# A change to a kernel

A Trainium2 kernel in raw Bass. Each change is traced through the code before it is run; then its result is given, and at the end why.

## The inputs

From the reference program:

~~~python
D_MODEL = 2048
BATCH = 1
SEQ = 256
DEPTH = 2
DEC_BATCH = 8
DEC_SEQ = 8
PAST_LEN = 2048
PAGE_SIZE = 128
MIX_WIDTH = D_MODEL
SB_HEAD_DIM = 64
SB_WIDTH = MIX_WIDTH // 4
SB_HEADS = SB_WIDTH // SB_HEAD_DIM
SB_BLOCK = 128
SB_BIAS_NEAR = -4.0
SB_BIAS_FAR = -10.0
SSD_HEAD_DIM = 64
SSD_WIDTH = MIX_WIDTH // 2
SSD_HEADS = SSD_WIDTH // SSD_HEAD_DIM
SSD_GROUPS = 2
SSD_STATE = 128
SSD_CONV = 4
SSD_CHUNK = 128
SSD_CONV_DIM = SSD_WIDTH + 2 * SSD_GROUPS * SSD_STATE
POOL_WIDTH = MIX_WIDTH - SB_WIDTH - SSD_WIDTH
POOL_WINDOWS = (2, 4, 8, 16)
POOL_GROUPS = len(POOL_WINDOWS)
POOL_GROUP_DIM = POOL_WIDTH // POOL_GROUPS
POOL_HIST = max(POOL_WINDOWS) - 1
D_FF = ((8 * D_MODEL // 3 + 255) // 256) * 256
FFN_CONV = 3
RMS_EPS = 1e-6
SPLITS = (SB_WIDTH, 2 * SB_WIDTH, 3 * SB_WIDTH,
          3 * SB_WIDTH + SSD_WIDTH,
          3 * SB_WIDTH + SSD_WIDTH + SSD_CONV_DIM,
          3 * SB_WIDTH + SSD_WIDTH + SSD_CONV_DIM + SSD_HEADS)
~~~

The reference program's inputs, by name, type and shape:

~~~text
x_prompt: float32 [1, 256, 2048]
x_sample: float32 [8, 8, 2048]
cache_k: float32 [2, 160, 128, 8, 64]
cache_v: float32 [2, 160, 128, 8, 64]
page_table: int32 [8, 16]
state_ssm: float32 [2, 8, 16, 64, 128]
state_ssm_conv: float32 [2, 8, 3, 1536]
state_pool: float32 [2, 8, 15, 512]
state_ffn_conv: float32 [2, 8, 2, 5632]
norm1: float32 [2, 2048]
w_in: float32 [2, 2048, 4624]
sb_bias: float32 [2, 8]
ssd_conv_w: float32 [2, 4, 1536]
ssd_conv_b: float32 [2, 1536]
dt_bias: float32 [2, 16]
a_log: float32 [2, 16]
d_skip: float32 [2, 16]
ssd_norm: float32 [2, 1024]
pool_w: float32 [2, 4, 128, 128]
pool_scale: float32 [2, 512]
w_out: float32 [2, 2048, 2048]
norm2: float32 [2, 2048]
w_gate: float32 [2, 2048, 5632]
w_up: float32 [2, 2048, 5632]
ffn_conv_w: float32 [2, 3, 5632]
ffn_conv_b: float32 [2, 5632]
w_down: float32 [2, 5632, 2048]
final_norm: float32 [2048]
~~~

## The kernel

This version passes the check below. Parts that the changes do not touch are left out, as marked.

~~~python
import concourse.bass as bass
from concourse import mybir
from collections import namedtuple
from contextlib import ExitStack
from itertools import count
F32 = mybir.dt.float32
F32R = mybir.dt.float32r
I32 = mybir.dt.int32
ALU = mybir.AluOpType
ACT = mybir.ActivationFunctionType
AX = mybir.AxisListType
ds = bass.ds
P = 128
D = 2048
DEPTH = 2
SEQ = 256
NB = 8
NT = 8
PAST = 2048
PAGE = 128
PAGES = PAST // PAGE
SAMP = NB * NT
TOK = SEQ + SAMP
KT = D // P
SBW = 512
SBH = 8
SBT = SBW // P
# ... lines 28 to 44 left out
DTC = 3 * SBW + SSW + CVD
XPC = DTC + SSH
ZC = 3 * SBW
# ... lines 48 to 58 left out
CHUNKS = 4 * PAIRS
CPAGES = 4
RING = 8
# ... lines 62 to 73 left out
       41: ("b", 2), 42: ("x", 2, 0), 43: ("x", 2, 1), 44: ("cum", 2),
       46: ("c", 2, 0), 47: ("c", 2, 1), 48: ("c", 2, 2), 49: ("c", 2, 3),
       51: ("y", 2, 0), 52: ("sum", 0), 53: ("y", 2, 1), 54: ("y", 2, 2), 55: ("T", 0, 0), 56: ("y", 2, 3),
       57: ("T", 0, 1), 59: ("Y", 0), 60: ("N", 0, 0), 61: ("N", 0, 1), 64: ("T", 1, 0), 66: ("T", 1, 1)}
for _i in range(2, NB):
    _s = 70 + 6 * (_i - 2)
    MIX.update({_s: ("T", _i, 0), _s + 1: ("Y", _i - 1), _s + 2: ("T", _i, 1), _s + 3: ("N", _i - 1, 0),
                _s + 4: ("N", _i - 1, 1)})
MIX.update({107: ("Y", 7), 108: ("N", 7, 0), 109: ("N", 7, 1), 112: ("sum", 1)})
SLOT = {step: slot for slot, step in MIX.items()}
assert len(SLOT) == len(MIX)
MIX_BANKS = (3, 7)
USE = {step: (i % 2, i // 2) for i, (slot, step) in enumerate(sorted(MIX.items()))}
USES = tuple(sum(b == bank for b, _ in USE.values()) for bank in range(2))
C_N1, C_N2, C_CW, C_CB, C_SN, C_PS = 0, 16, 32, 80, 92, 100
C_FW, C_FB, NPAR = 104, 236, 280
K_ID, K_GE, K_LE, K_ONE, K_NEG, K_SLE, K_SONE, K_SNEG, K_CNT, K_SEQ, K_HEAD, K_TOK, NCON = (
    0, 128, 256, 384, 512, 896, 960, 1024, 1088, 1152, 1160, 1162, 1194)
Views = namedtuple("Views", "hh hl qkv q k v z v_tok hbuf za prow plrow crow k_tok rn an kT wz lq zn rz wq o_rows y y_lo"
                            " y_hi out0 xw s_seq snew seg cs csS cbm ptailP bm sel p1 p2 pdiff fh fl")
def build(nc, a, o):
    with ExitStack() as ctx:
        at = [16512]
        def sb_at(name, shape, dt, offset):
            return nc.alloc_sbuf_tensor_at(name, shape, dt, offset=offset)
        def size(shape):
            n = 4
            for s in shape[1:]:
                n *= s
            return n
        def sb(name, shape, dt=F32):
            off = at[0]
            at[0] += (size(shape) + 31) // 32 * 32
# ... lines 107 to 112 stand in the diff
        hl_at = at[0]
        hl = sb("hl", [P, KT, TOK], F32R)
        ah_at = at[0]
        ah = sb("ah", [P, KT, TOK], F32R)
        al_at = at[0]
        al = sb("al", [P, KT, TOK], F32R)
        raw_at = at[0]
        raw = sb("raw", [P, 4, 8, 256])
        w_at = at[0]
        wh = sb("wh", [P, 2, 8, 256], F32R)
        wl = sb("wl", [P, 2, 8, 256], F32R)
        con = sb("con", [P, NCON])
        tok_m = sb("tok_m", [P, SBT, 2, NT])
        neg_m = sb("neg_m", [P, PAIRS * SAMP])
        head_m = sb("head_m", [P, 2])
        hot_m = sb("hot_m", [P, SBH])
        eights = sb("eights", [P, 2, 16])
        places = sb("places", [P, 4, NT])
        par = sb("par", [P, NPAR])
        hbias = sb("hbias", [P, SBH])
        hot = sb("hot", [P, SBH])
        hb = sb("hb", [P, 1])
        dskip = sb("dskip", [P, SST])
        skips = sb("skips", [P, SSH])
        dtb = sb("dtb", [SSH, 2])
        cend = sb("cend", [SSH, 10])
        ext_at = at[0]
        ext = sb("ext", [P, 2, SEQ + CVK - 1 + NB * (NT + CVK - 1)])
        rstd = sb("rstd", [P, TOK])
        hist_at = at[0]
        hist_c = sb("hist_c", [P, CVT, 24])
        tail_c = sb("tail_c", [P, CVT, 27])
        wdt_at = at[0]
        wdt_raw = sb("wdt_raw", [P, KT, SSH])
        wdt_hi = sb("wdt_hi", [P, KT, SSH], F32R)
        wdt_lo = sb("wdt_lo", [P, KT, SSH], F32R)
        dtT = sb("dtT", [SSH, 2, TOK])
        pages = sb("pages", [1, NB * PAGES], I32)
        xc_at = at[0]
        xc = sb("xc", [P, CVT, TOK])
        xp_at = at[0]
        XPL = SEQ + PH + NB * (NT + PH)
        xp = sb("xp", [P, PLT, XPL])
        assert at[0] <= nc.sbuf_usable_end, at[0]
        wnT = sb_at("wnT", [SAMP, PAIRS, P], F32, wdt_at)
# ... lines 158 to 164 stand in the diff
        xtok = sb_at("xtok", [P, SSW + NG * NS], F32, raw_at + 24576)
        seg3 = sb_at("seg3", [P, 4, P], F32, raw_at + 29696)
        tk = sb_at("tk", [P, 8, SSH], F32, raw_at + 31744)
        dec = sb_at("dec", [P, SST, 10], F32, raw_at + 32256)
        sT = sb_at("sT", [P, 2, SSW], F32, w_at + 24576)
        s1T = sT[:, 0, :]
        snat = sT[:, 1, :].rearrange("p (j n) -> p j n", j=SST)
        s_seq1 = sb_at("s_seq1", [P, SST, NS], F32, xc_at)
        s_seq2 = sb_at("s_seq2", [P, SST, NS], F32, xc_at + 4096)
        ctail = sb_at("ctail", [27, CVD], F32, w_at + 24576)
        pool_lo = sb_at("pool_lo", [P, PLT, TOK], F32R, xp_at)
        poolw = sb_at("poolw", [P, PLT, P], F32, hist_at)
        ptmp = sb_at("ptmp", [P, PLT, NB * PH], F32, ext_at)
        ptail = sb_at("ptail", [P, POOLW], F32, ext_at + 1920)
        hist_f = sb_at("hist_f", [P, FT, 16], F32, xc_at)
        frow = sb_at("frow", [112, FF // 4], F32, xc_at + 2816)
        tail_f = sb_at("tail_f", [P, FT, 32], F32, xc_at + 2816)
        gc = sb_at("gc", [P, 2, TOK], F32, xc_at + 8448)
        ftail = [sb_at(f"ftail{i}", [P, 16, 32], F32, at_) for i, at_ in enumerate((xc_at + 11008, xc_at + 13056, xp_at + 5120))]
        sums = [sb_at("sums0", [P, 4, TOK], F32, xp_at), sb_at("sums1", [P, 4, TOK], F32, wdt_at)]
        o_l0 = sb_at("o_l0", [P, 8, 256], F32R, raw_at + 24576)
        def layer_views(l):
            r1, r2 = ((hh_at, ah_at), (ah_at, hh_at))[l % 2]
            def at_(name, shape, offset, dt=F32):
                return sb_at(f"{name}_{l}", shape, dt, offset)
            hi, lo = ((hh, hl), (ah, al))[l % 2]
            qkv = at_("qkv", [P, 3 * SBT, TOK], r2)
            return Views(
                hh=hi, hl=lo, qkv=qkv, q=qkv[:, 0:SBT, :], k=qkv[:, SBT:2 * SBT, :], v=qkv[:, 2 * SBT:3 * SBT, :],
                z=at_("z", [P, SST, TOK], r2 + 15360),
                v_tok=at_("v_tok", [P, 3, SBW], r2 + 25600),
                hbuf=at_("hbuf", [P, 4, 384], r2 + 31744),
                za=at_("za", [P, 2, 384], r2 + 37888),
# ... lines 198 to 200 left out
                k_tok=at_("k_tok", [P, 3, SBW], r1 + 5120),
# ... lines 202 to 234 left out
        xin = [[sb_at(f"xin{c}{h}", [P, D // 2], F32, ah_at + at_) for h, at_ in enumerate(pair)]
               for c, pair in enumerate(((0, 20480), (4096, 24576), (8192, 28672)))]
        tok_sq = sb_at("tok_sq", [P, 4, 2], F32, xp_at)
        tok_sum = sb_at("tok_sum", [P, 4], F32, xp_at + 32)
        on_diag = sb_at("on_diag", [P, 3, P], F32, xp_at + 64)
        out_at = (ah_at, hh_at)[(DEPTH - 1) % 2]
        xout = sb_at("xout", [P, 3, D], F32, out_at)
        grow = sb_at("grow", [P, D], F32, out_at + 24576)
        last_sq = sb_at("last_sq", [P, 2, TOK], F32, out_at + 32768)
        tok_root = sb_at("tok_root", [P, 4], F32, out_at + 35328)
        ps = [ctx.enter_context(nc.psum_tensor(f"ps{i}", [P, 512], F32)) for i in range(8)]
        ident = con[:, K_ID:K_ID + P]
        tri_ge = con[:, K_GE:K_GE + P]
        tri_le = con[:, K_LE:K_LE + P]
        ones = con[:, K_ONE:K_ONE + P]
        at_stage = {n: sem(f"{n}_at_stage") for n in ("pe", "act", "dve", "pool")}
        raw_loaded = [sem(f"raw_loaded{i}") for i in range(4)]
        hi_done, lo_done, unit_done, group_out = sem("hi_done"), sem("lo_done"), sem("unit_done"), sem("group_out")
        conv_done, silu_done, part_ready = sem("conv_done"), sem("silu_done"), sem("part_ready")
        con_loaded = sem("con_loaded")
        ident_loaded, pages_loaded, x_loaded = sem("ident_loaded"), sem("pages_loaded"), [sem("x_loaded0"), sem("x_loaded1")]
        x_T, x_out, x_squares, diag_ready = (sem("x_T"), {"act": sem("x_out_act"), "dve": sem("x_out_dve")},
                                             sem("x_squares"), sem("diag_ready"))
        grow_loaded, last_T, last_out, last_squares = (sem("grow_loaded"), sem("last_T"), sem("last_out"),
                                                       sem("last_squares"))
        last_sum, last_mean, last_root, last_scale, last_stored = (sem("last_sum"), sem("last_mean"), sem("last_root"),
                                                                   sem("last_scale"), sem("last_stored"))
        scaled_out = {"act": sem("scaled_act"), "dve": sem("scaled_dve")}
        wdt_loaded = sem("wdt_loaded")
        par_loaded, rows_loaded, rows_T, par_out = sem("par_loaded"), sem("rows_loaded"), sem("rows_T"), sem("par_out")
        frow_loaded, frow_T = sem("frow_loaded"), sem("frow_T")
        h_hi, h_lo, squares, sq_sum, mean_sq, root = (sem("h_hi"), sem("h_lo"), sem("squares"), sem("sq_sum"),
                                                      sem("mean_sq"), sem("root"))
        wdt_split, wdt_ready, dt_mm, dt_rows = sem("wdt_split"), sem("wdt_ready"), sem("dt_mm"), sem("dt_rows")
        wz_zero = sem("wz_zero")
        k_tok_T, k_tok_out, v_tok_T, v_tok_out = sem("k_tok_T"), sem("k_tok_out"), sem("v_tok_T"), sem("v_tok_out")
        kv_stored, q_ready = sem("kv_stored"), sem("q_ready")
        z_mm, z_out, z_log, z_sp, s_mm, z_arg, z_w = (
# ... lines 273 to 279 stand in the diff
        n_mm, n_in, n_log, n_arg, n_w, n_T, n_out = (sem("n_mm"), sem("n_in"), sem("n_log"), sem("n_arg"), sem("n_w"),
                                                     sem("n_T"), sem("n_out"))
        q_mm, q_abs, q_log, q_arg, q_w, w_T, w_out = (sem("q_mm"), sem("q_abs"), sem("q_log"), sem("q_arg"), sem("q_w"),
                                                      sem("w_T"), sem("w_out"))
        p_masked, p_fold, p_high, p_low = sem("p_masked"), sem("p_fold"), sem("p_high"), sem("p_low")
        dt_abs, dt_log, cend_sum, cend_exp = sem("dt_abs"), sem("dt_log"), sem("cend_sum"), sem("cend_exp")
        sel_loaded, poolw_loaded = sem("sel_loaded"), sem("poolw_loaded")
        mix_mm, mix_read = [sem(f"mix_mm{i}") for i in range(2)], [sem(f"mix_read{i}") for i in range(2)]
        blk_exp, blk_xw, c_min, c_exp, c_w = sem("blk_exp"), sem("blk_xw"), sem("c_min"), sem("c_exp"), sem("c_w")
        ptail_in, p_diff, p_hi = sem("ptail_in"), sem("p_diff"), sem("p_hi")
        y_sq, y_sq_s, y_ms, y_root, y_normed, y_high = (
            sem("y_sq"), sem("y_sq_s"), sem("y_ms"), sem("y_root"), sem("y_normed"), sem("y_high"))
        s_loaded, s_stored = [sem(f"s_loaded{i}") for i in range(4)], [sem(f"s_stored{i}") for i in range(4)]
        s_decayed, s_bm, snew_stored = sem("s_decayed"), sem("s_bm"), sem("snew_stored")
        conv_stored = sem("conv_stored")
        tail_stored, ftail_turned = sem("tail_stored"), sem("ftail_turned")
        passed, pool_step = sem("passed"), sem("pool_step")
        block = ctx.enter_context(nc.Block())
        def alone(eng):
            eng.sem_inc(passed, 1)
        def meet(eng, me, stage):
            eng.drain().then_inc(at_stage[me], 1)
            for other in at_stage:
                if other != me:
                    eng.wait_ge(at_stage[other], stage)
        def stage(l, m):
            return l * MEETS + m
        def summed(eng, l, b, g):
            eng.wait_ge(group_out, (l * BODIES + b) * 2 + (g + 3))
        def body_steps(eng, l, b, n):
            eng.wait_ge(unit_done, (l * BODIES + b) * 8 + (n + 4))
        def body_done(eng, l, b):
            eng.wait_ge(unit_done, (l * BODIES + b) * 8 + 12)
# ... lines 313 to 339 left out
        @block.sync
        def _(sync):
            def unit(l, body, s, w, row, rows, col):
                sync.wait_ge(lo_done, (l * BODIES + body) * 8 + (2 * s + 2))
                alone(sync)
                sync.dma_start(raw[:, s, 0:rows, :],
                               w.rearrange("l (k p) n -> l p k n", p=P)[l, :, row:row + rows, ds(col, 256)]
                               ).then_inc(raw_loaded[s], 16)
            def body(l, b, w, row, rows, col0, col1, w1=None):
                for s in range(4):
                    unit(l, b, s, w if s < 2 or w1 is None else w1, row + (s % 2) * rows, rows,
                         col0 if s < 2 else col1)
            def x_in(h):
                cols = slice(h * (D // 2), (h + 1) * (D // 2))
                for c in range(2):
                    sync.dma_start(xin[c][h][:], a["x_prompt"][0, c * P:(c + 1) * P, cols]).then_inc(x_loaded[h], 16)
                sync.dma_start(xin[2][h][0:SAMP, :], a["x_sample"].rearrange("b t d -> (b t) d")[:, cols]
                               ).then_inc(x_loaded[h], 16)
            for l in range(DEPTH):
                s_seq = views[l].s_seq
                if l == 0:
                    x_in(0)
                    for s in range(4):
                        unit(l, B_QKV, s, a["w_in"], 8 * (s // 2), 8, 256 * (s % 2))
                        if s == 1:
                            x_in(1)
                    steps_in(sync, 0)
                    sync.dma_start(pages[:], a["page_table"].rearrange("b p -> (b p)").unsqueeze(0)
                                   ).then_inc(pages_loaded, 16)
                    sync.wait_ge(pages_loaded, 16)
                with sync.Fori(0 if l else 1, 3) as i:
                    body(l, i + B_QKV, a["w_in"], 0, 8, i * 512, i * 512 + 256)
                with sync.Fori(0, 3) as i:
# ... lines 373 to 378 stand in the diff
                        written(sync, l, "y", 1, 3)
                    elif i < 4:
                        read(sync, l, "y", 2, 3)
                    else:
# ... lines 383 to 400 stand in the diff
                            if slot == SLOT["y", 2, 3] + 4 * i - 1:
                                state_in(i)
                        for i in range(4, NB):
                            if slot == SLOT["N", i - 4, 1] + 3:
                                state_in(i)
                def out_unit(s, i):
                    unit(l, B_OUT if i is None else i + B_OUT, s, a["w_out"], 8 - 8 * (s % 2), 8,
                         (0 if i is None else i * 512) + 256 * (s // 2))
                def first_out(s):
                    unit(l, B_OUT, s, a["w_out"], (8, 8, 0, 0)[s], 8, 256 * (s % 2))
                sync.wait_ge(k_T, l * (CHUNKS * 8) + CHUNKS * 8 - 4)
# ... lines 412 to 417 stand in the diff
                for eng in ("pe", "dve", "pool"):
                    sync.wait_ge(at_stage[eng], stage(l, M_MIX))
                first_out(3)
                with sync.Fori(1, 4) as i:
                    for s in range(4):
                        out_unit(s, i)
                t0 = 0
                for part, tiles in enumerate(PARTS):
                    up, down = B_PART[part]
                    with sync.Fori(0, tiles // 2) as i:
                        body(l, i + up, a["w_gate"], 0, 8, i * 256 + t0 * P, i * 256 + t0 * P, a["w_up"])
                    if part == 2 and l + 1 < DEPTH:
                        body_done(sync, l, B_PART[1][1] + 3)
                        params_in(sync, l + 1)
                        steps_in(sync, l + 1)
                    with sync.Fori(0, 4) as i:
                        body(l, i + down, a["w_down"], t0, tiles // 2, i * 512, i * 512 + 256)
                    t0 += tiles
            for n in range(6):
                c, h = n // 2, n % 2
                T, cols = tokens(c)[1], slice(h * (D // 2), (h + 1) * (D // 2))
                sync.wait_ge(scaled_out[("dve", "act")[h]], c + 1)
                dst = o["y_prompt"][0, c * P:(c + 1) * P, :] if c < 2 else o["y_sample"].rearrange("b t d -> (b t) d")
                sync.dma_start(dst[:, cols], xout[0:T, c, cols]).then_inc(last_stored, 16)
            sync.wait_ge(last_stored, 6 * 16)
        @block.gpsimd
        def _(pool):
            pool.dma_start(con[:, 0:P], a["con"][:, 0:P]).then_inc(ident_loaded, 16)
            pool.wait_ge(x_loaded[1], 48)
            pool.dma_start(con[:, P:], a["con"][:, P:]).then_inc(con_loaded, 16)
            steps = count(1)
            def settled():
                pool.wait_ge(pool_step, next(steps))
            def square(buf, g, last=KT // 2 - 1):
                two = x[:, 2 * g:2 * g + 2, :]
                mm = pool.tensor_tensor(buf[:, 2:4, :] if g else buf[:, 0:2, :], two, two, ALU.mult)
                if g:
                    pool.drain()
                    mm = pool.tensor_tensor(buf[:, 0:2, :], buf[:, 0:2, :], buf[:, 2:4, :], ALU.add)
                    pool.drain()
                if g == last:
                    mm.then_inc(squares, 1)
            def histories_in(l):
                for dst, src in (
                    (views[l].crow[0][:], a["state_ssm_conv"][l].rearrange("b k c -> (b k) c")[:, 0:CVD // 2]),
                    (views[l].crow[1][:], a["state_ssm_conv"][l].rearrange("b k c -> (b k) c")[:, CVD // 2:]),
                    (views[l].plrow[:], a["state_pool"][l].rearrange("b k c -> (b k) c")),
                    (hbias[:], a["sb_bias"][l].unsqueeze(0).broadcast_to([P, SBH])),
                    (skips[:], a["d_skip"][l].unsqueeze(0).broadcast_to([P, SSH])),
                    (dtb[:, 0:1], a["dt_bias"][l].unsqueeze(1)),
                    (dtb[:, 1:2], a["a_log"][l].unsqueeze(1)),
                ):
                    pool.dma_start(dst, src).then_inc(rows_loaded, 16)
            histories_in(0)
            pool.wait_ge(pages_loaded, 16)
            pool.wait_ge(con_loaded, 16)
# ... lines 474 to 479 stand in the diff
                pool.wait_ge(v_tok_out, l * 3 + 3)
                for name, src in (("k", k_tok), ("v", v_tok)):
                    pool.dma_start(o[f"new_{name}_prompt"][l, 0].rearrange("(c p) h d -> p c (h d)", p=P),
                                   src[:, 0:2, :]).then_inc(kv_stored, 16)
                    pool.dma_start(o[f"new_{name}_sample"][l].rearrange("b t h d -> (b t) (h d)"),
                                   src[0:SAMP, 2, :]).then_inc(kv_stored, 16)
                def value_in(q, k):
                    if q:
                        pool.wait_ge(v_used, l * (CHUNKS * 8) + (8 * (q - 1) + k + 1))
                    at_page = (q // 4 * 2 + k // 4) * PAGES + 4 * (3 - q % 4) + k % 4
                    page = pool.value_load(pages[0:1, at_page:at_page + 1], min_val=0, max_val=a["cache_v"].shape[1] - 1)
                    pool.dma_start(vring[:, k, :], a["cache_v"][l, page].rearrange("s h d -> s (h d)")
                                   ).then_inc(v_loaded[k], 16)
                xps = xp[:, :, SEQ + PH:].rearrange("p g (b t) -> p g b t", b=NB)
                def pooled_sum(g, n):
                    w = 2 ** n
                    src = (p2, p1)[n % 2][:] if n else xp[:, g, :]
                    dst = (p1, p2)[n % 2][:]
                    pool.tensor_tensor(dst[:, 2 * w - 1:], src[:, 2 * w - 1:], src[:, w - 1:XPL - w], ALU.add
                                       ).then_inc(pool_step, 1)
                    settled()
                def pooled_mean(g):
                    win, src = WINS[g], (p1, p2)[g % 2][:]
                    news = pdiff[:, g, SEQ:TOK].rearrange("p (b t) -> p b t", b=NB)
                    pool.tensor_scalar(pdiff[:, g, 0:SEQ], src[:, PH:PH + SEQ], 1.0 / win, None, ALU.mult)
                    pool.tensor_scalar(news, src[:, SEQ + PH:].rearrange("p (b t) -> p b t", b=NB)[:, :, PH:], 1.0 / win,
                                       None, ALU.mult).then_inc(pool_step, 1)
                    settled()
                    pool.tensor_tensor(pdiff[:, g, 0:16], src[:, PH:PH + 16], con[:, K_CNT + 16 * g:K_CNT + 16 * g + 16],
                                       ALU.mult).then_inc(pool_step, 1)
                    settled()
                    pool.tensor_tensor(pdiff[:, g, 0:SEQ], pdiff[:, g, 0:SEQ], xp[:, g, PH:PH + SEQ], ALU.subtract)
# ... lines 512 to 561 left out
                for k in range(RING):
# ... lines 563 to 608 left out
                for g in range(KT // 2):
# ... lines 610 to 627 left out
                n = KT // 2 if l + 1 < DEPTH else KT // 2 - 1
# ... lines 629 to 633 left out
        def _(act):
# ... lines 635 to 671 left out
            def plane_high(dst, t, col):
                act.activation(dst, x[:, t, :], ACT.Copy, scale=par[:, col + t:col + t + 1]).then_inc(h_hi, 1)
# ... lines 674 to 715 left out
            for l in range(DEPTH):
# ... lines 717 to 798 left out
                def step(s):
                    if s not in MIX:
                        return
                    kind, *at = MIX[s]
                    b, bank = USE[MIX[s]][0], ps[MIX_BANKS[USE[MIX[s]][0]]]
                    if kind == "s":
# ... lines 805 to 810 left out
                    elif kind == "pool":
# ... lines 812 to 814 left out
                    elif kind == "T":
# ... lines 816 to 928 left out
            act.activation(last_sq[:], x[:, KT - 2:KT, :], ACT.Square).then_inc(last_squares, 1)
# ... lines 930 to 937 left out
        def _(pe):
# ... lines 939 to 977 left out
            DOWN = [down for _, down in B_PART]
# ... lines 979 to 983 left out
            def params_T(l, bank):
                pe.wait_ge(par_loaded, (l + 1) * 144)
                for c, (n, col) in enumerate(((104, 0), (88, 104), (88, 192))):
                    mm = pe.transpose(ps[bank][:, col:col + n], views[l].prow[0:n, c, :], ident[0:n, 0:n])
                mm.then_inc(rows_T, 1)
            pe.sem_inc(unit_done, 4)
            def x_half(h):
                pe.wait_ge(x_loaded[h], 48)
                for n in range(6):
# ... lines 993 to 997 left out
                    for i in range(4):
                        at_ = (4 * j + i) * P
                        mm = pe.transpose(ps[X_BANKS[h][n]][:, i * T:(i + 1) * T], xin[c][h][0:T, at_:at_ + P], ident[0:T, 0:T])
                    mm.then_inc(x_T, 1)
            def last_rows(j):
                summed(pe, DEPTH - 1, B_PART[2][1] + j, 1)
                for c in range(3):
# ... lines 1005 to 1007 left out
                    for i in range(4):
                        mm = pe.transpose(ps[4 + c][0:T, i * P:(i + 1) * P], x[:, 4 * j + i, t0:t0 + T], ident)
# ... lines 1010 to 1013 left out
            for l in range(DEPTH):
# ... lines 1015 to 1024 left out
                def histories():
                    pe.wait_ge(rows_loaded, (l + 1) * (7 * 16))
                    for t in range(CVT):
                        mm = pe.transpose(ps[5][:, t * 24:t * 24 + 24], crow[t // 6][:, (t % 6) * P:(t % 6 + 1) * P],
                                          ident[0:24, 0:24])
                    mm.then_inc(rows_T, 1)
                    for t in range(PLT):
                        mm = pe.transpose(ps[6][:, t * 120:t * 120 + 120], plrow[:, t * P:(t + 1) * P],
                                          ident[0:120, 0:120])
                    mm.then_inc(rows_T, 1)
                def dt_product():
                    pe.wait_ge(wdt_ready, l + 1)
                    for t in range(KT):
                        pe.matmul(ps[4][0:SSH, 0:TOK], wdt_hi[:, t, :], hh[:, t, :], start=(t == 0), stop=False)
                        pe.matmul(ps[4][0:SSH, 0:TOK], wdt_hi[:, t, :], hl[:, t, :], start=False, stop=False)
                        mm = pe.matmul(ps[4][0:SSH, 0:TOK], wdt_lo[:, t, :], hh[:, t, :], start=False,
                                       stop=(t == KT - 1))
                    mm.then_inc(dt_mm, 1)
                def in_ready(row):
                    pe.wait_ge(h_lo, l * 32 + row + 1)
# ... lines 1045 to 1076 left out
                def values_T(c):
# ... lines 1078 to 1084 left out
                    for t in range(SBT):
                        mm = pe.transpose(ps[7][0:T, t * P:(t + 1) * P], v[:, t, c * P:c * P + T], ident)
# ... lines 1087 to 1108 left out
                def first_body():
                    for s in range(4):
# ... lines 1111 to 1113 left out
                        for h in range(2):
                            pe.wait_ge(lo_done, 2 * s + h + 9)
                            for kk in range(4 * h, 4 * h + 4):
# ... lines 1117 to 1119 left out
                                for t in range(2):
# ... lines 1121 to 1123 left out
                                    pe.matmul(out, wh[:, s % 2, kk, w], hl[:, row, :], start=False, stop=False)
                                    mm = pe.matmul(out, wl[:, s % 2, kk, w], hh[:, row, :], start=False, stop=row == KT - 1)
                            mm.then_inc(unit_done, 1)
                        if s == 0:
                            x_half(1)
                        if s == 2:
                            first_between()
                if l == 0:
                    first_body()
                    products(l, B_QKV + 1, 2, h_planes, side=heads)
                else:
                    products(l, B_QKV, 3, h_planes, between=first_between, ready=in_ready, side=heads)
                products(l, B_XBC, 3, h_planes, side=heads)
                products(l, B_Z, 2, h_planes, side=heads)
                products(l, B_XP, 1, h_planes, side=heads)
                meet(pe, "pe", stage(l, M_IN))
                for c in range(3):
                    T = P if c < 2 else SAMP
                    for t in range(SBT):
                        mm = pe.transpose(ps[c][0:T, t * P:(t + 1) * P], k[:, t, c * P:c * P + T], ident)
                    mm.then_inc(k_tok_T, 1)
                def new_scores():
                    pe.wait_ge(q_ready, l + 1)
                    for pi in range(PAIRS):
                        for bb in range(2):
                            for j in range(SBT):
                                mm = pe.matmul(ps[6][32 * j:32 * j + 32, SAMP * pi:SAMP * pi + SAMP], qp[:, pi, bb, j, :],
                                               k[:, j, SEQ:TOK], start=(bb == 0), stop=(bb == 1))
                    mm.then_inc(n_mm, 1)
                def new_keys():
                    pe.wait_ge(n_w, l + 1)
                    for pi in range(PAIRS):
                        mm = pe.transpose(ps[6][0:SAMP, P * pi:P * pi + P], zn[:, SAMP * pi:SAMP * pi + SAMP], ident)
# ... lines 1157 to 1167 stand in the diff
                        pe.wait_ge(kT_out[eng], l * (CHUNKS * 4) + (4 * q + 2 * bb + 2))
                    if bb == 0 and q >= 2:
                        pe.wait_ge(q_arg, l * CHUNKS + (q - 1))
                    elif bb == 0:
                        pe.wait_ge(k_tok_out, l * 3 + q + 1)
                    for j in range(SBT):
                        mm = pe.matmul(ps[q % 2][32 * j:32 * j + 32, :], qp[:, q // 4, bb, j, :], kT[bb][:, j, :],
                                       start=(bb == 0), stop=(bb == 1))
                    mm.then_inc(q_mm, 1)
                def weights_T(q):
                    pe.wait_ge(q_w, l * CHUNKS + (q + 1))
                    if q == 0:
                        pe.wait_ge(k_tok_out, l * 3 + 3)
                    if q:
                        pe.wait_ge(w_out, l * CHUNKS + q)
                    if q >= 5 and q % 4 == 1:
                        pe.wait_ge(p_low, l * PAIRS + (q - 1) // 4)
                    for p in range(CPAGES):
                        mm = pe.transpose(ps[2][:, p * P:(p + 1) * P], wq[:, p * P:(p + 1) * P], ident)
                    mm.then_inc(w_T, 1)
                def value_page(q, k):
                    first, last = q % 4 == 0 and k == 0, q % 4 == 3 and k == 7
                    if k == 0:
                        pe.wait_ge(w_out, l * CHUNKS + (q + 1))
                    pe.wait_ge(v_loaded[k], l * (16 * CHUNKS) + 16 * (q + 1))
                    if first:
                        if q:
                            pe.wait_ge(p_masked, l * PAIRS + q // 4)
                        else:
                            pe.wait_ge(n_out, l + 1)
                        for j in range(SBT):
                            pe.matmul(ps[6][32 * j:32 * j + 32, 0:P], wnT[:, q // 4, 32 * j:32 * j + 32],
                                      v_tok[0:SAMP, 2, j * P:(j + 1) * P], start=True, stop=False)
# ... lines 1201 to 1209 left out
                def step(s):
                    if s not in MIX:
                        return
                    kind, *at = MIX[s]
# ... lines 1214 to 1217 left out
                    if kind in ("b", "x", "cum", "c", "y"):
# ... lines 1219 to 1223 left out
                    if kind == "b":
                        for t in range(NG):
                            pe.transpose(bank[0:T, t * P:(t + 1) * P], xc[:, SST + t, cols], ident)
                        for i in range(2):
                            mm = pe.transpose(bank[0:T, 256 + i * SSH:256 + (i + 1) * SSH], dtT[:, i, cols],
                                              ident[0:SSH, 0:SSH])
                    elif kind == "x":
                        for t in range(4):
                            mm = pe.transpose(bank[0:T, t * P:(t + 1) * P], xc[:, 4 * at[1] + t, cols], ident)
                    elif kind == "cum":
# ... lines 1234 to 1239 left out
                    elif kind == "c":
# ... lines 1241 to 1244 left out
                    elif kind == "y":
# ... lines 1246 to 1257 left out
                    elif kind == "s":
# ... lines 1259 to 1269 left out
                    elif kind == "n":
# ... lines 1271 to 1276 left out
                    elif kind == "ctail":
                        for t in range(4):
                            mm = pe.transpose(bank[0:27, t * P:(t + 1) * P], tail_c[:, 4 * at[0] + t, :], ident)
                    elif kind == "ptail":
                        pe.wait_ge(ptail_in, l + 1)
                        for t in range(PLT):
                            if at[0] == 0:
                                mm = pe.transpose(bank[0:PH, t * P:(t + 1) * P], xp[:, t, SEQ:SEQ + PH], ident)
                            else:
                                mm = pe.transpose(bank[0:NB * PH, t * P:(t + 1) * P], ptmp[:, t, :], ident)
                    elif kind == "dec":
# ... lines 1288 to 1290 left out
                    elif kind == "pool":
# ... lines 1292 to 1295 left out
                    elif kind == "T":
                        i, h = at
                        pe.wait_ge(s_loaded[i % 4], l * 32 + 16 * (i // 4 + 1))
                        for j in range(4):
                            mm = pe.transpose(bank[:, j * P:(j + 1) * P], s_seq[i % 4][:, 4 * h + j, :], ident)
                    elif kind == "Y":
# ... lines 1302 to 1308 left out
                    elif kind == "N":
# ... lines 1310 to 1317 left out
                    elif kind == "sum":
# ... lines 1319 to 1371 left out
                def gate_history():
                    pe.wait_ge(frow_loaded, (l + 1) * 64)
                    summed(pe, l, B_OUT, 1)
                    for t in range(FT):
                        r = slice(32 * (t // 11), 32 * (t // 11) + 16)
                        mm = pe.transpose(ps[4 + t // 11][:, (t % 11) * 16:(t % 11 + 1) * 16],
                                          frow[r, (t % 11) * P:(t % 11 + 1) * P], ident[r, r])
                    mm.then_inc(frow_T, 1)
                products(l, B_OUT + 1, 3, (out_high, out_low), between=gate_history, swap=1)
                def h_ready(row):
                    pe.wait_ge(h_lo, row + (l * 32 + 17))
# ... lines 1383 to 1406 left out
        def _(dve):
# ... lines 1408 to 1466 left out
            def plane_low(n, high, low, t, col):
                dve.wait_ge(h_hi, (n - 1) * KT + (t + 1))
                dve.scalar_tensor_tensor(low, x[:, t, :], par[:, col + t:col + t + 1], high.bitcast(F32),
                                         ALU.mult, ALU.subtract).then_inc(h_lo, 1)
# ... lines 1471 to 1525 left out
            def row_masks():
                eighth, of_seq = eights[:, 0, :], eights[:, 1, 0:8]
                at_t, from_t, seq = places[:, 0, :], places[:, 1, :], places[:, 2, 0:2]
                by_e = ident.rearrange("p (a e t) -> p a e t", e=2, t=NT)
                dve.wait_ge(ident_loaded, 16)
                dve.tensor_reduce(eighth, ident.rearrange("p (a t) -> p a t", t=NT), AX.X, ALU.add)
                dve.tensor_reduce(at_t, ident.rearrange("p (a t) -> p t a", t=NT), AX.X, ALU.add)
# ... lines 1533 to 1579 left out
            for l in range(DEPTH):
# ... lines 1581 to 1651 left out
                def x_diagonal():
# ... lines 1653 to 1657 left out
                    for c in range(3):
                        T = tokens(c)[1]
                        mm = dve.tensor_scalar(on_diag[0:T, c, 0:T], ident[0:T, 0:T], tok_sum[0:T, c:c + 1], None, ALU.mult)
# ... lines 1661 to 1758 left out
                def step(s):
                    if s not in MIX:
                        return
                    kind, *at = MIX[s]
                    b, bank = USE[MIX[s]][0], ps[MIX_BANKS[USE[MIX[s]][0]]]
                    if kind in ("s", "T"):
                        return
                    written(dve, l, *MIX[s])
                    if kind in ("b", "x", "cum", "y", "c"):
# ... lines 1768 to 1770 left out
                    if kind == "c":
# ... lines 1772 to 1779 left out
                    elif kind == "b":
# ... lines 1781 to 1784 left out
                    elif kind == "x":
# ... lines 1786 to 1790 left out
                    elif kind == "cum":
# ... lines 1792 to 1798 left out
                    elif kind == "y":
# ... lines 1800 to 1805 left out
                    elif kind == "n":
# ... lines 1807 to 1811 left out
                    elif kind == "ctail":
                        dve.tensor_copy(ctail[:, 512 * at[0]:512 * at[0] + 512], bank[0:27, :]).then_inc(mix_read[b], 1)
                    elif kind == "ptail":
                        rows = (PH, NB * PH)[at[0]]
                        dve.tensor_copy((ptailP, ptail)[at[0]][0:rows, :], bank[0:rows, :]).then_inc(mix_read[b], 1)
                    elif kind == "dec":
                        dve.tensor_copy(dec[:], bank[:, 0:80].rearrange("p (j c) -> p j c", j=SST)
                                        ).then_inc(mix_read[b], 1)
                    elif kind == "pool":
# ... lines 1821 to 1825 left out
                    elif kind == "Y":
# ... lines 1827 to 1833 left out
                    elif kind == "N":
# ... lines 1835 to 1840 left out
                    elif kind == "sum":
# ... lines 1842 to 1888 left out
                        dve.tensor_tensor(out0[s][1][:, 4 * h:4 * h + 4, :], raw[:, s, 4 * h:4 * h + 4, :],
                                          out0[s][0][:, 4 * h:4 * h + 4, :].bitcast(F32), ALU.subtract).then_inc(lo_done, 1)
                for qn in range(CHUNKS + 3):
                    for k in range(8):
                        slot = 8 * qn + k
                        for s, at_ in enumerate(((CHUNKS, 1), (CHUNKS, 6), (CHUNKS + 2, 7))):
                            if (qn, k) == at_:
                                out_lo(s)
                        if qn < CHUNKS and k % 2 == 0:
                            key_copy(qn, k + 1)
                        if slot == 0:
                            prompt_low()
                        if slot == 1:
                            new_arguments()
                        if slot == 4:
                            new_sums()
                        if slot == 5:
                            dve.memset(wz[:], 0.0)
                            dve.drain().then_inc(wz_zero, 1)
                        if slot == SLOT["y", 0, 0]:
                            dve.wait_ge(kv_stored, l * 64 + 64)
                        if k == 3 and 1 <= qn <= CHUNKS:
                            chunk_relu(qn - 1)
                        if k == 5 and 1 <= qn <= CHUNKS:
                            chunk_argument(qn - 1)
                        if k == 6 and qn >= 6 and qn % 4 == 2:
                            pair_low((qn - 6) // 4)
                        if k == 7 and qn >= 5 and qn % 4 == 1:
                            pair_mask((qn - 5) // 4)
                        if slot - 3 in MIX and MIX[slot - 3][0] == "c":
                            head_weights(*MIX[slot - 3][1:])
                        step(slot)
# ... lines 1921 to 1926 stand in the diff
                def gate_history():
                    dve.wait_ge(frow_T, l + 1)
                    for part in range(4):
                        dve.tensor_copy(hist_f[:, 11 * part:11 * part + 11, :].rearrange("p c k -> p (c k)"),
                                        ps[4 + part][:, 0:11 * 16])
                    dve.memset(tail_f[:, :, 18:], 0.0)
                    dve.drain()
                def first_sum(g):
                    body_steps(dve, l, B_OUT, 6 + 2 * g)
                    take_sum(0, g, ((ps[4], ps[5]), (ps[3], ps[7]))[g])
                out_lo(3)
                first_sum(0)
                sum_bodies(l, B_OUT, lambda: (first_sum(1), ffn_low(0, 0)), 8, ffn_low, scale=gate_history, first=1)
                lo(l, B_PART[0][0], 0)
                take(l, B_OUT, 3, 1, take_sum)
                lo(l, B_PART[0][0], 1)
                ffn_low(3, 0)
                ffn_low(3, 1)
                left, t0, done = None, 0, 0
                for part, tiles in enumerate(PARTS):
                    up, down = B_PART[part]
                    def take_gate_up(i, g, banks, t0=t0, done=done):
                        if g == 0:
                            c0 = i * 2 + t0
                            e2 = ext_fill(banks, lambda t: hist_f[:, ds(c0 + t, 1), :].rearrange(
                                "p c (b k) -> p (c b) k", b=NB), 2)
                            for t in range(2):
                                dve.tensor_copy(tail_f[:, ds(c0 + t, 1), 0:2].rearrange("p c k -> p (c k)"),
                                                ext[:, t, E0 - 2:E0])
                                dve.tensor_copy(tail_f[:, ds(c0 + t, 1), 2:18].rearrange("p c (b k) -> p (c b) k", b=NB),
                                                e2[:, t, :, H3 + NT - 2:])
                            conv(lambda t: gc[:, t, :], e2, FK, lambda kk, t: par[:, ds(c0 + (t + C_FW + kk * FT), 1)],
# ... lines 1959 to 2020 left out
_INS = ["x_prompt", "x_sample", "cache_k", "cache_v", "page_table", "state_ssm", "state_ssm_conv", "state_pool",
# ... lines 2022 to 2061 left out
def kernel(**inputs):
# ... lines 2063 to 2069 left out
    for name in _INS + ["con", "sel"]:
        arr = _np.ascontiguousarray({"con": con, "sel": sel}[name] if name in ("con", "sel") else inputs[name])
        arrays[f"in_{name}"] = arr
        ins[name] = nc.dram_tensor(f"in_{name}", arr.shape, _mybir.dt.from_np(arr.dtype), kind="ExternalInput").ap()
    for name, shape in _OUTS:
        outs[name] = nc.dram_tensor(f"out_{name}", shape, F32, kind="ExternalOutput").ap()
    build(nc, ins, outs)
    r = _run(nc, [arrays], core_ids=[0])
    return tuple(r.results[0][f"out_{name}"] for name, _ in _OUTS)
~~~

## The check

Each version is built for the chip and then run in the instruction-level simulator with its race detector on. The run must end, and the outputs must be finite and agree with the reference within bounds. A version can fail by a data race, a semaphore race, a deadlock, NaN or inf, wrong values, a read of memory that it has not written, or a refusal by the build. The simulator fills memory that was never written with NaN and refuses most reads of bytes that still belong to an earlier tile. The race detector takes semaphore waits and drains, with what follows from them, as order. Queue order serves between TensorE's matmuls and transposes, except in the row-tile case below; on another engine it does not order a compute instruction's write after an earlier compute instruction's read, whatever the distance. It also counts as data races, when nothing orders them, two engines on one PSUM bank and 32-partition quadrant, reads included; two matmuls from different row tiles of one tiling mode into one bank and quadrant; and two Pool instructions in which different Q7 cores both read or both write the same 16 partitions, the cores being counted from each operand's start partition. A wait on an engine's compute instruction covers its earlier compute instructions. Most reads of SBUF or PSUM bytes last written under another tensor's name are refused, padding included.

## Change 1, to the kernel above

~~~diff
--- before.py
+++ after.py
@@ -107,6 +107,7 @@
             return sb_at(name, shape, dt, off)
         def sem(name):
             return ctx.enter_context(nc.semaphore(name))
+        x_at = at[0]
         x = sb("x", [P, KT, TOK])
         hh_at = at[0]
         hh = sb("hh", [P, KT, TOK], F32R)
@@ -158,7 +159,9 @@
         sn = sb_at("sn", [P, PAIRS * SAMP], F32, wdt_at + 2048)
         sp = sb_at("sp", [P, 2, 384], F32, wdt_at)
         kT1 = sb_at("kT1", [P, SBT, 512], F32, w_at + 16384)
-        kring = sb_at("kring", [P, RING, SBW], F32, raw_at)
+        kring = [sb_at("kring0", [P, RING, SBW], F32, x_at + 4096), sb_at("kring1", [P, RING, SBW], F32, raw_at)]
+        x_late = x[:].rearrange("p k t -> p (k t)")[:, 1024:1024 + RING * SBW]
+        x_kept = nc.dram_tensor("x_kept", (P, RING * SBW), F32, kind="Internal").ap()
         sq2 = [sb_at("sq0", [P, 512], F32, raw_at + 16384), sb_at("sq1", [P, 512], F32, raw_at + 18432)]
         qp = sb_at("qp", [P, PAIRS, 2, SBT, 32], F32, raw_at + 20480)
         vring = sb_at("vring", [P, RING, SBW], F32, w_at)
@@ -273,7 +276,8 @@
             sem("z_mm"), sem("z_out"), sem("z_log"), sem("z_sp"), sem("s_mm"), sem("z_arg"), sem("z_w"))
         o_mm, o_out, o_hi = sem("o_mm"), sem("o_out"), sem("o_hi")
         qk_ready, v_ready = sem("qk_ready"), sem("v_ready")
-        k_loaded = [sem(f"k_loaded{i}") for i in range(RING)]
+        k_loaded = [[sem(f"k_loaded{i}_{j}") for j in range(RING // 2)] for i in range(2)]
+        x_stored, x_back = sem("x_stored"), sem("x_back")
         v_loaded, v_used = [sem(f"v_loaded{i}") for i in range(RING)], sem("v_used")
         k_T = sem("k_T")
         kT_out = {"act": sem("kT_out_act"), "dve": sem("kT_out_dve")}
@@ -373,6 +377,14 @@
                     body(l, i + B_XBC, a["w_in"], 0, 8, i * 512 + XBC, i * 512 + (XBC + 256))
                 with sync.Fori(0, 2) as i:
                     body(l, i + B_Z, a["w_in"], 0, 8, i * 512 + ZC, i * 512 + (ZC + 256))
+                def key_in(q, k):
+                    at_page = (q // 4 * 2 + k // 4) * PAGES + 4 * (3 - q % 4) + k % 4
+                    page = sync.value_load(pages[0:1, at_page:at_page + 1], min_val=0, max_val=a["cache_k"].shape[1] - 1)
+                    sync.dma_start(kring[q % 2][:, k, :], a["cache_k"][l, page].rearrange("s h d -> s (h d)")
+                                   ).then_inc(k_loaded[q % 2][k // 2], 16)
+                sync.wait_ge(x_stored, 16 * (l + 1))
+                for k in range(RING):
+                    key_in(0, k)
                 body(l, B_XP, a["w_in"], 0, 8, XPC, XPC + 256)
                 def state_in(i):
                     if i == 0:
@@ -383,18 +395,14 @@
                         sync.wait_ge(s_stored[i % 4], l * 32 + 16)
                     sync.dma_start(s_seq[i % 4][:], a["state_ssm"][l, i].rearrange("(j e) p n -> (e p) j n", e=2)
                                    ).then_inc(s_loaded[i % 4], 16)
-                for q in range(CHUNKS):
+                for q in range(1, CHUNKS):
                     for k in range(RING):
-                        slot = RING * (q - 1) + k
-                        if q == 0:
+                        slot = RING * (q - 2) + k
+                        if q == 1:
                             sync.wait_ge(lo_done, (l * BODIES + B_XP + 1) * 8 + 2 * (k // 4) + 2)
                         else:
                             sync.wait_ge(k_T, l * (CHUNKS * 8) + (slot + 1))
-                        at_page = (q // 4 * 2 + k // 4) * PAGES + 4 * (3 - q % 4) + k % 4
-                        page = sync.value_load(pages[0:1, at_page:at_page + 1], min_val=0,
-                                               max_val=a["cache_k"].shape[1] - 1)
-                        sync.dma_start(kring[:, k, :], a["cache_k"][l, page].rearrange("s h d -> s (h d)")
-                                       ).then_inc(k_loaded[k], 16)
+                        key_in(q, k)
                         if slot == SLOT["y", 1, 3] + 2:
                             state_in(0)
                         for i in range(1, 4):
@@ -412,6 +420,7 @@
                 first_out(0)
                 sync.wait_ge(k_T, l * (CHUNKS * 8) + CHUNKS * 8)
                 first_out(1)
+                sync.dma_start(x_late, x_kept).then_inc(x_back, 16)
                 sync.wait_ge(q_mm, l * GROUPS + GROUPS)
                 sync.wait_ge(q_arg, l * CHUNKS + CHUNKS)
                 first_out(2)
@@ -474,6 +483,9 @@
             for l in range(DEPTH):
                 (hh, hl, sb_qkv, q, k, v, z, v_tok, hbuf, za, prow, plrow, crow, k_tok, rn, an, kT, wz, lq, zn, rz, wq, o_rows,
                  y, y_lo, y_hi, out0, xw, s_seq, snew, seg, cs, csS, cbm, ptailP, bm, sel, p1, p2, pdiff, fh, fl) = views[l]
+                pool.wait_ge(h_hi, l * 32 + KT)
+                pool.wait_ge(h_lo, l * 32 + KT)
+                pool.dma_start(x_kept, x_late).then_inc(x_stored, 16)
                 meet(pool, "pool", stage(l, M_IN))
                 pool.dma_start(sel[:], a["sel"]).then_inc(sel_loaded, 16)
                 pool.wait_ge(k_tok_out, l * 3 + 3)
@@ -1157,11 +1169,11 @@
                     mm.then_inc(n_T, 1)
                 def key_page(q, k):
                     n = 8 * q + k
-                    pe.wait_ge(k_loaded[k], l * (16 * CHUNKS) + 16 * (q + 1))
+                    pe.wait_ge(k_loaded[q % 2][k // 2], l * (16 * CHUNKS) + 32 * (q // 2 + 1))
                     if n >= 2:
                         pe.wait_ge(kT_out[("act", "dve")[n % 2]], l * (CHUNKS * 4) + n // 2)
                     for j in range(SBT):
-                        mm = pe.transpose(ps[4 + n % 2][:, j * P:(j + 1) * P], kring[:, k, j * P:(j + 1) * P], ident)
+                        mm = pe.transpose(ps[4 + n % 2][:, j * P:(j + 1) * P], kring[q % 2][:, k, j * P:(j + 1) * P], ident)
                     mm.then_inc(k_T, 1)
                 def chunk_z(q, bb):
                     for eng in ("act", "dve"):
@@ -1921,6 +1933,7 @@
                         norm_y(slot)
                 dve.memset(ext[:], 0.0)
                 meet(dve, "dve", stage(l, M_MIX))
+                dve.wait_ge(x_back, 16 * (l + 1))
                 def ffn_low(i, g):
                     for t in (4 * i + 2 * g, 4 * i + 2 * g + 1):
                         plane_low(l * 2 + 2, ffn_plane(fh, t), ffn_plane(fl, t), t, C_N2)
~~~

### Trace

1. The diff, hunk by hunk.
- H1 records `x_at`, the base of `x` ([P, 16, 320] fp32, 20480 B per partition).
- H2 splits `kring` in two: `kring0` at `x_at + 4096` (8·512·4 = 16384 B), `kring1` at `raw_at`. It adds the view `x_late` and the DRAM tensor `x_kept`.
- H3 makes `k_loaded` 2×4 semaphores and adds `x_stored`, `x_back`.
- H4 (sync) defines `key_in`, waits on `x_stored`, and loads chunk 0 before body `B_XP`.
- H5 (sync) runs the loop from q = 1 with `slot = RING * (q - 2) + k`; the `state_in` triggers move with `slot`.
- H6 (sync) restores `x_late` from `x_kept` after `first_out(1)`, raising `x_back`.
- H7 (pool) waits on `h_hi`, `h_lo` and stores `x_late` to `x_kept`, raising `x_stored`.
- H8 (pe) changes the `k_loaded` wait and reads `kring[q % 2]`.
- H9 (dve) waits on `x_back` after the `M_MIX` meet.

2. Constants and extents. The value 8 groups into pairs by `q // 4 * 2 + k // 4`, so PAIRS = 4 and CHUNKS = 16 for NB = 8; the line itself is left out. `x_late` covers elements 1024..5119 of 5120, bytes 4096..20479. `kring0` covers the same bytes and ends exactly at `hh_at`. No SBUF is added. `x_late` starts inside plane 3 (elements 960..1279), so planes 3 to 15 are overwritten. Both new DMAs are plain fp32 copies, contiguous per partition, legal on either queue.

3. Is `x` final and fully read when it is saved? Pool waits `h_hi >= l*32 + 16` and `h_lo >= l*32 + 16`. `plane_low` waits `h_hi >= (n-1)*16 + t + 1`; the FFN call uses n = 2l+2, so the input norm is n = 2l+1 and takes counts l*32+1..l*32+16. This agrees with `pe.wait_ge(h_lo, l * 32 + row + 1)`. At l = 0 the waits are 16, at l = 1 they are 48. These cover the ACT and DVE reads of all 16 planes and the earlier instructions of both engines. The calls of Pool's own `square`, which reads `x`, sit in left-out lines, as do any PE reads of `x` before `M_IN`. Chunk 0 overwrites `x` only after `sync.wait_ge(x_stored, 16 * (l + 1))`, which closes the write-after-read against the saving DMA.

4. Can the `x_stored` wait deadlock? Sync reaches it after issuing the QKV, XBC and Z bodies. `h_hi` and `h_lo` reach l*32+16 before the first QKV product ends, with no need of body `B_XP`. Pool issues the save before `meet(pool, "pool", stage(l, M_IN))`, so the meet does not block it. At l = 0 pool needs `pages_loaded` and `con_loaded` first, both raised early. The wait is met.

5. `k_loaded` counts. Semaphore [r][j] receives two DMAs per chunk of parity r, 32 per chunk, 8 chunks per layer: 256 = 16·CHUNKS, matching `l * (16 * CHUNKS)`. For q = 0 and 1 the wait is 32, for q = 2 and 3 it is 64, for q = 15 it is 256, and at l = 1, q = 0 it is 288. Totals agree.

6. Two DMAs share each semaphore. The Trainium skill, "DMA: Bandwidth & Descriptors", warns that a later DMA's early completions can fill a count. The wait is on the full 32 of the pair, so the question is whether a DMA of chunk q+2 can be in flight before the PE wait passes. `key_in(q+2, k)` follows `k_T >= l*128 + 8q + k + 1`, raised by `key_page(q, k)`. For k = 2j that page already waited for both DMAs of the pair. So `key_in(2, 0)` is issued only after [0][0] stood at 32. The second wait, in `key_page(q, 2j+1)`, asks the same value and follows it on the same engine. No mixed count can meet these waits.

7. Ring reuse. `key_in(q, k)` for q ≥ 2 overwrites `kring[q % 2][:, k]`, last read by `key_page(q-2, k)`, increment number 8(q−2)+k+1 = slot+1. For q = 2, k = 0 that is 1; q = 8, k = 3 gives 52; q = 15, k = 7 gives 112. The increment is attached to the last transpose. For q = 1 the target is `raw_at`: pages 0..3 are bytes 0..8191 = `raw[:, 0]`, pages 4..7 are `raw[:, 1]`, guarded by the `lo_done` wait with +2 and +4 past body `B_XP`, the same form as in `unit` for the next use of those slots.

8. The `state_in` triggers. Slots now run from −8 (q = 1) to 111 (q = 15, k = 7); before, they reached 119. The latest trigger is `SLOT["N", 3, 1] + 3`. With i = 4, s = 82, so ("N", 3, 1) is 86 and the trigger is 89. All eight are still issued. Each follows the same wait `k_T >= slot + 1` as before, so its place against PE progress is unchanged. One difference: sync has then issued chunks further ahead, which can only free PE. A blocking `state_in` at slot s delays loads needed by PE at page s+17, later than the former s+9, so no new cycle arises.

9. The restore. It follows `k_T >= l*128 + 128`, so all reads of `kring0` (last use q = 14) are complete. `x_kept` was written before `x_stored`, which sync waited on. The bytes return under the name `x`. At l = 1 the new save reads `x` after `h_lo` ≥ 48, downstream of DVE's `x_back` wait, which orders it after the layer-0 restore read `x_kept`. `first_out(0)` and `(1)` write `raw[:, 0:2]` after `k_T` 124 and 128, covering q = 15 in `kring1`.

10. Readers of `x` after the restore. DVE waits on `x_back` before `first_sum(0)`, whose `take_sum` body is left out. `plane_low(l*2+2, ...)` reads `x` on DVE after that wait. ACT's `plane_high` and Pool's `square` read `x` after the output sums are added; their waits are left out. They need the summed `x`, and if DVE writes it, the order follows from its `x_back` wait. Apart from the restore, no printed line touches `x` by name between the save and `M_MIX`: the mixer steps use `xc`, `xp`, `xtok`. The names `kring0` and `x` are each written before being read.

11. Weighing. The counts, ring reuse, save and restore all close on printed lines. The remaining exposure lies in left-out code: a use of `x` by another engine between the save and DVE's `x_back` wait, or a Pool `square` read not covered before chunk 0 lands. The riskiest new access is the restore into `x_late`, closed against the transposes by `sync.wait_ge(k_T, l * (CHUNKS * 8) + CHUNKS * 8)` and against later readers by `dve.wait_ge(x_back, 16 * (l + 1))`. The forecast is a pass, with a data race as the next most likely outcome.

Verdict before the run: it passes the check (chance of passing: 70 in 100).

### Result

The version passed the check. It also gave the right result on a Trainium2 chip.

## Why change 1 passed

A near version read memory that it had not written, or went out of bounds:

~~~text
RuntimeError: Attempt to read data for sbuf tensor x_late_89 (id: 46) accessed memory that's potentially conflicting with
  - x_49 (line 98, 
~~~

From that version to this one:

~~~diff
--- before.py
+++ after.py
@@ -161,5 +161,5 @@
         kT1 = sb_at("kT1", [P, SBT, 512], F32, w_at + 16384)
         kring = [sb_at("kring0", [P, RING, SBW], F32, x_at + 4096), sb_at("kring1", [P, RING, SBW], F32, raw_at)]
-        x_late = sb_at("x_late", [P, RING * SBW], F32, x_at + 4096)
+        x_late = x[:].rearrange("p k t -> p (k t)")[:, 1024:1024 + RING * SBW]
         x_kept = nc.dram_tensor("x_kept", (P, RING * SBW), F32, kind="Internal").ap()
         sq2 = [sb_at("sq0", [P, 512], F32, raw_at + 16384), sb_at("sq1", [P, 512], F32, raw_at + 18432)]
@@ -421,5 +421,5 @@
                 sync.wait_ge(k_T, l * (CHUNKS * 8) + CHUNKS * 8)
                 first_out(1)
-                sync.dma_start(x_late[:], x_kept).then_inc(x_back, 16)
+                sync.dma_start(x_late, x_kept).then_inc(x_back, 16)
                 sync.wait_ge(q_mm, l * GROUPS + GROUPS)
                 sync.wait_ge(q_arg, l * CHUNKS + CHUNKS)
@@ -486,5 +486,5 @@
                 pool.wait_ge(h_hi, l * 32 + KT)
                 pool.wait_ge(h_lo, l * 32 + KT)
-                pool.dma_start(x_kept, x_late[:]).then_inc(x_stored, 16)
+                pool.dma_start(x_kept, x_late).then_inc(x_stored, 16)
                 meet(pool, "pool", stage(l, M_IN))
                 pool.dma_start(sel[:], a["sel"]).then_inc(sel_loaded, 16)
~~~

The change borrows bytes 4096..20479 of `x` for `kring0`, saves them to `x_kept` and restores them later. It could most easily have broken at the name under which those bytes are saved and restored.

The deciding rule is the check's own: most reads of bytes last written under another tensor's name are refused. In the near version `x_late` was a separate tensor, `sb_at("x_late", [P, RING * SBW], F32, x_at + 4096)`. The message names the pair: a read of `x_late_89` conflicting with `x_49`. It does not name the instruction. Among the printed lines the sole reader of `x_late` is `pool.dma_start(x_kept, x_late[:])`, so that save is likely the one: its bytes were last written as `x`.

The passing line, `x_late = x[:].rearrange("p k t -> p (k t)")[:, 1024:1024 + RING * SBW]`, makes `x_late` a view of `x`. The save reads `x` as `x`, and the restore writes `x` back under its own name, so `plane_low` later reads bytes of the right owner.

Both forms address the same bytes (1024 × 4 = 4096), so the near version would likely give the same values on a chip (not run). Ordering holds through `sync.wait_ge(x_stored, 16 * (l + 1))`, `sync.wait_ge(k_T, l * (CHUNKS * 8) + CHUNKS * 8)` and `dve.wait_ge(x_back, 16 * (l + 1))`.

The trace in hindsight. Steps 9 and 10 decided it: "The bytes return under the name `x`". The name under which the save reads was not tested on its own, and that is likely where the near version failed.

Step 8 is right in "page s+17, later than the former s+9": at slot s sync has just issued page s+16, formerly s+8; the next is s+17, formerly s+9, so those figures stand. 

Step 2 inferred PAIRS = 4 and CHUNKS = 16 from the indexing. Steps 3, 7 and 10 rested on left-out lines. The pass with the race detector on settles the doubts about Pool's `square` reads and other engines' uses of `x`; the chip run gave the right result.

To carry over. When part of a live SBUF tensor is saved to DRAM, lent to another tensor and restored, check that the save and the restore go through a view of the original tensor rather than a second tensor at the same offset. The simulator refuses most reads of bytes last written under another name.
